# A change to a kernel

A Trainium2 kernel in Tile. Each change is traced through the code before it is run; then its result is given, and at the end why.

## The inputs

From the reference program:

~~~python
D_MODEL = 1024
BATCH = 1
SEQ = 1024
DEPTH = 1
DEC_BATCH = 1
DEC_SEQ = 1024
PAST_LEN = 128
HEAD_DIM = 64
A_HEADS = 8
A_KV = 2
B_HEADS = 8
B_KV = 2
A_WIDTH = A_HEADS * HEAD_DIM
B_WIDTH = B_HEADS * HEAD_DIM
WINDOW = 128
BLOCK = 128
N_META = 16
GRID_W = 64
ROPE_THETA = 10000.0
LN_EPS = 1e-5
RMS_EPS = 1e-6
NEG_INF = -1e30
ALPHA = (2.0 * DEPTH) ** 0.25
BETA = (8.0 * DEPTH) ** -0.25
IN_SPLITS = (A_HEADS * HEAD_DIM, A_KV * HEAD_DIM, A_KV * HEAD_DIM, A_WIDTH,
             B_HEADS * HEAD_DIM, B_KV * HEAD_DIM, B_KV * HEAD_DIM, B_WIDTH,
             D_MODEL, D_MODEL)
D_IN = sum(IN_SPLITS)
kernel_name = "hybrid_window_axial_gqa_encoder"
_drawn_inputs = setup_inputs
def setup_inputs(seed: int = 0) -> dict:
    key = jax.random.key(seed)
    ks = jax.random.split(key, 13)
    f32 = jnp.float32
    return {
        "x_prompt": jax.random.normal(ks[0], (BATCH, SEQ, D_MODEL), f32),
        "x_sample": jax.random.normal(ks[1], (DEC_BATCH, DEC_SEQ, D_MODEL), f32),
        "meta_tokens": jax.random.normal(ks[2], (N_META, D_MODEL), f32),
        "w_in": jax.random.normal(ks[3], (DEPTH, D_MODEL, D_IN), f32) * D_MODEL ** -0.5,
        "attn_a_sink": jax.random.normal(ks[4], (DEPTH, A_HEADS), f32) * 0.5,
        "q_norm_b": 1.0 + 0.02 * jax.random.normal(ks[5], (DEPTH, HEAD_DIM), f32),
        "k_norm_b": 1.0 + 0.02 * jax.random.normal(ks[6], (DEPTH, HEAD_DIM), f32),
        "w_branch_a": jax.random.normal(ks[7], (DEPTH, A_WIDTH, D_MODEL), f32) * (A_WIDTH ** -0.5 * BETA),
        "w_branch_b": jax.random.normal(ks[8], (DEPTH, B_WIDTH, D_MODEL), f32) * (B_WIDTH ** -0.5 * BETA),
        "w_out": jax.random.normal(ks[9], (DEPTH, D_MODEL, D_MODEL), f32) * (D_MODEL ** -0.5 * BETA),
        "ln_gain": 1.0 + 0.02 * jax.random.normal(ks[10], (DEPTH, D_MODEL), f32),
        "ln_bias": 0.02 * jax.random.normal(ks[11], (DEPTH, D_MODEL), f32),
    }
def setup_inputs(seed=0):
    import zlib
    import numpy as np
    out = dict(_drawn_inputs(seed))
    spreads = {}
    factors = {'meta_tokens': 8.0,
     'w_in': 4.794,
     'attn_a_sink': 8.0,
     'q_norm_b': 8.0,
     'k_norm_b': 8.0,
     'w_branch_a': 5.43,
     'w_branch_b': 8.0,
     'w_out': 4.8,
     'ln_gain': 2.919,
     'ln_bias': 2.83}
    for name, (base, spread) in spreads.items():
        noise = np.random.default_rng([zlib.crc32(name.encode()), seed]).standard_normal(out[name].shape)
        drawn = base * np.exp(spread * noise) if base else spread * noise
        out[name] = __import__('jax').numpy.asarray(drawn.astype(out[name].dtype))
    for name, factor in factors.items():
        out[name] = (out[name] * factor).astype(out[name].dtype)
    return out
~~~

## The kernel

This version passes the check below. Parts that the changes do not touch are left out, as marked.

~~~python
from contextlib import ExitStack
import heapq
import math
import re
from types import SimpleNamespace
import numpy as np
import concourse.bass as bass
from concourse import mybir
from concourse._compat import with_exitstack
F32 = mybir.dt.float32
F32R = mybir.dt.float32r
BF16 = mybir.dt.bfloat16
# ... lines 13 to 15 left out
AX = mybir.AxisListType
PSUM = bass.MemoryType.PSUM
DRAM = bass.MemoryType.DRAM
P = 128
D = 1024
S = 1024
NT = S // P
KT = D // P
HD = 64
NH = 8
# ... lines 26 to 36 stand in the diff
    "act": {"pe": 0.28, "act": 0.13, "dve": 0.15, "pool": 0.18, "dma": 0.18},
    "dve": {"pe": 0.26, "act": 0.13, "dve": 0.13, "pool": 0.16, "dma": 0.15},
    "pool": {"pe": 0.15, "act": 0.08, "dve": 0.09, "pool": 0.1, "dma": 0.15},
}
# ... lines 41 to 55 stand in the diff
COL = {"qa": 0, "ka": 512, "za": 768, "qb": 1280, "kb": 1792, "zb": 2048, "ga": 2560, "gb": 3584}
def constants():
    def table(pos, dim):
        inv = (np.float32(10000.0) ** (-np.arange(0, dim, 2, dtype=np.float32) / np.float32(dim))).astype(np.float32)
        ang = pos.astype(np.float32)[:, None] * inv[None]
        return np.cos(ang), np.sin(ang)
    def ta(pos):
        c, s = table(pos, 64)
        return np.stack([np.concatenate([c, c], 1), np.concatenate([-s, s], 1)], 1)
    def tb(row, col):
        cr, sr = table(row, 32)
        cc, sc = table(col, 32)
        return np.stack([np.concatenate([cr, cr, cc, cc], 1), np.concatenate([-sr, sr, -sc, sc], 1)], 1)
    tok = np.arange(S)
    meta = np.arange(NM)
    tiles = lambda t: np.ascontiguousarray(t.reshape(NT, P, 2, HD).transpose(1, 0, 2, 3)).astype(np.float32)
    c = {}
    c["rope_a"] = tiles(ta(tok + NM))
    c["rope_b"] = tiles(tb(tok // 64, tok % 64))
    c["rope_ma"] = ta(meta).astype(np.float32)
    c["rope_mb"] = tb(meta - NM, meta - NM).astype(np.float32)
# ... lines 77 to 89 stand in the diff
    def __init__(self, buf, shape, dims, box, steps=()):
        self.buf, self.shape, self.dims, self.box, self.steps = buf, tuple(shape), dims, box, steps
    def _with(self, shape, dims, box, *step):
        return View(self.buf, shape, dims, box, self.steps + (step,))
    def __getitem__(self, idx):
        full = idx if isinstance(idx, tuple) else (idx,)
        full += (slice(None),) * (len(self.shape) - len(full))
        shape, dims, box = [], [], list(self.box)
        for i, n, r in zip(full, self.shape, self.dims):
            one = not isinstance(i, slice)
            l, h, _ = (i, i + 1, 1) if one else i.indices(n)
            if r is not None:
                box[r] = (box[r][0] + l, box[r][0] + h)
            if not one:
                shape.append(h - l)
                dims.append(r)
        return self._with(shape, dims, box, "__getitem__", (idx,), {})
    def rearrange(self, pattern, **sizes):
        left, right = (re.findall(r"\([^)]*\)|\S+", side) for side in pattern.split("->"))
        size, dim = dict(sizes), {}
        for group, n, r in zip(left, self.shape, self.dims):
            names = group.strip("()").split()
            known = [size[k] for k in names if k in size]
            for k in names:
                size.setdefault(k, n // math.prod(known))
                dim[k] = r if len(names) == 1 else None
        groups = [g.strip("()").split() for g in right]
        return self._with([math.prod(size[k] for k in g) for g in groups],
                          [dim[g[0]] if len(g) == 1 else None for g in groups], self.box, "rearrange", (pattern,), sizes)
    def bitcast(self, dtype):
        return self._with(self.shape, self.dims, self.box, "bitcast", (dtype,), {})
    def unsqueeze(self, i):
        put = lambda t, v: (*t[:i], v, *t[i:])
        return self._with(put(self.shape, 1), put(self.dims, None), self.box, "unsqueeze", (i,), {})
    def to_broadcast(self, shape):
        return self._with(shape, [None] * len(shape), self.box, "to_broadcast", (shape,), {})
# ... lines 126 to 132 left out
        self.make, self.space, self.real, self.uses, self.before, self.ring = make, space, None, [], (), None
# ... lines 134 to 140 left out
        self.plan, self.real, self.id = plan, real, name
    def __getattr__(self, name):
        return lambda *a, **k: self.plan.record(self, name, a, k)
class Plan:
    def __init__(self, nc):
        self.ops, self.rings, self.key = [], {}, 0.0
        self.engines = [Engine(self, e, n) for e, n in
                        ((nc.tensor, "pe"), (nc.scalar, "act"), (nc.vector, "dve"), (nc.gpsimd, "pool"), (nc.sync, "dma"))]
        self.free = {e.id: 0.0 for e in self.engines}
        self.bus, self.tables = 0.0, None
    def tile(self, pool, shape, dtype, tag=None, name=None, bufs=1, space="sbuf"):
        name = name or tag
        buf = Buf(lambda: pool.tile(shape, dtype, name=name, **({"tag": tag, "bufs": bufs} if tag else {})), space)
        if tag is None:
            buf.real = buf.make()
        else:
            ring = buf.ring = self.rings.setdefault((id(pool), tag), [])
            buf.tag = tag
            ring.append(buf)
            for o in ring[-1 - bufs:-bufs]:
                o.over = True
            buf.before = [u[0] for o in ring[-1 - bufs:-bufs] + ring[-2 - bufs:-1 - bufs] for u in o.uses]
        return View(buf, shape, range(len(shape)), [(0, n) for n in shape])
    def record(self, eng, name, a, k):
# ... lines 165 to 170 left out
        for v in views:
            assert not v.buf.over, "the slot of a tile is given away before its last use"
            w = any(v is o for o in outs)
            bank = v.buf.space == "psum"
# ... lines 175 to 203 left out
    def issue(self):
# ... lines 205 to 217 left out
        for _ in self.ops:
            t, e = min((self.free[e] if ready[e] else max(self.free[e], wait[e][0][0]), e)
                       for e in self.free if ready[e] or wait[e])
            while wait[e] and wait[e][0][0] <= t:
# ... lines 222 to 247 left out
def encoder(ctx, tc, d, out):
# ... lines 249 to 251 left out
    dma = nc.sync.dma_start
    act = nc.scalar.activation
    tt = nc.vector.tensor_tensor
    ptt = nc.gpsimd.tensor_tensor
    mm = nc.tensor.matmul
    def pool(name, bufs, stack=ctx, space="sbuf", **k):
# ... lines 258 to 263 left out
    dram = pool("scratch", 1, space="dram")
    wp = pool("w", 1)
    xp = pool("x", 2)
# ... lines 267 to 271 left out
    ysc = [[dram.tile([P, 4, P], F32, name=f"ysc{b}_{i}") for i in range(2 * NT)] for b in range(2)]
# ... lines 273 to 276 left out
    def bank(tag, bufs, n=512):
        return ps_b.tile([P, n], F32, tag=tag, bufs=bufs)
    def rsqrt_steps(pool, x, n, rows, tag):
        y = pool.tile([P, n], F32, tag=tag + "y", name=tag + "y")[:rows]
        a = pool.tile([P, n], F32, tag=tag + "a", name=tag + "a")[:rows]
        ts, stt = nc.vector.tensor_scalar, nc.vector.scalar_tensor_tensor
# ... lines 283 to 303 left out
    def weight(pool, src, kt, tag, sub=None):
        cols = src.shape[1]
        hi = pool.tile([P, kt, cols], F32R, tag=tag + "h")
        lo = pool.tile([P, kt, cols], F32R, tag=tag + "l")
# ... lines 308 to 313 left out
        return (hi, lo), [lambda k=k, o=o: piece(k, o) for o in range(0, cols, n) for k in range(kt)]
# ... lines 315 to 319 left out
    def x_tile():
        return [xp.tile([P, KT, P], F32R, tag="x" + e) for e in "hl"]
    def load_x(src, x=None, k0=0, sub=None):
        hi, lo = x = x or x_tile()
        for k in range(0, src.shape[1], 4):
            f = xp.tile([P, 4, P], F32, tag="xf", bufs=XF)
# ... lines 326 to 345 left out
    def rope(pool, b, src, tab, nh, rows, tags):
        t1, t2, o = (pool.tile([P, nh, HD], F32, tag=tag, name="rope_" + tag, bufs=n)[:rows] for tag, n in tags)
        C, Sn = tab
        tt(out=t1, in0=src, in1=C.unsqueeze(1).to_broadcast([rows, nh, HD]), op=ALU.mult)
        nb, w = (1, 32) if b == 0 else (2, 16)
        s4 = src.rearrange("p h (b s w) -> p h b s w", b=nb, s=2)
        o4 = t2.rearrange("p h (b s w) -> p h b s w", b=nb, s=2)
# ... lines 353 to 358 left out
        def finish(rstd=None):
            if rstd is None:
                ptt(out=o, in0=t1, in1=t2, op=ALU.add)
            else:
                tt(out=o, in0=t1, in1=rstd.unsqueeze(2).to_broadcast([rows, nh, HD]), op=ALU.mult)
            return o
        return finish
    def rms_steps(pool, src, nh, rows, tag):
        sq = pool.tile([P, nh, HD], F32, tag=tag + "s", name=tag + "sq", bufs=1)[:rows]
        act(sq, src, AF.Square)
        ms = pool.tile([P, nh], F32, tag=tag + "ms", name=tag + "ms")[:rows]
        rstd, steps = rsqrt_steps(pool, ms, nh, rows, tag)
        steps = [lambda: nc.vector.reduce_sum(out=ms, in_=sq, axis=AX.X),
                 lambda: nc.vector.tensor_scalar(out=ms, in0=ms, scalar1=1.0 / HD, scalar2=1e-6, op0=ALU.mult, op1=ALU.add)] + steps
# ... lines 373 to 375 left out
    def gates(x, i, c, w, bank_, pool_, tag=("sg", 2), later=None):
        pg = bank(*bank_)
        project(pg, x, w, KT, 0, 512)
        sg = pool_.tile([P, 512], F32, tag=tag[0], name="sg", bufs=tag[1])
        def store(src=sg):
            act(sg, src, AF.Sigmoid)
            dma(gsc[i][c], sg)
        if later is None:
            store(pg)
        else:
            act(sg, pg, AF.Copy)
            later.append(store)
    GATE = [COL[n] + h for h in (0, 512) for n in ("ga", "gb")]
    ac_ctx, first = ExitStack(), ExitStack()
    ac = pool("ac", 1, ac_ctx)
    ws = pool("ws", 1, first)
    wk = pool("wk1", 2, first)
    stage = lambda: wk.tile([P, 512], F32, tag="wf", bufs=WF1)
# ... lines 394 to 400 left out
    ident = load(const, "ident", [P, P], d["ident"])
    def rope_tile(b):
        return ac.tile([P, NT, 2, HD], F32, tag=f"rope{b}", bufs=1)
    def fold(o, src, g):
        rows, nt = src.shape[0], src.shape[1]
        ptt(out=o[:, :, 0], in0=src[:, :, 0], in1=g[:rows].unsqueeze(1).to_broadcast([rows, nt, HD]), op=ALU.mult)
        g4 = g[:rows].rearrange("p (b s w) -> p b s w", b=2, s=2)
        for t in range(nt):
            s4 = src[:, t, 1].rearrange("p (b s w) -> p b s w", b=2, s=2)
            o4 = o[:, t, 1].rearrange("p (b s w) -> p b s w", b=2, s=2)
            for s in range(2):
                ptt(out=o4[:, :, s], in0=s4[:, :, s], in1=g4[:, :, 1 - s], op=ALU.mult)
        return o
    gains = ac.tile([P, 2, HD], F32, name="gains")
    for i, n in enumerate(("qg", "kg")):
        dma(gains[:, i], d[n].to_broadcast([P, HD]))
    rope_a = rope_tile(0)
    dma(rope_a, d["rope_a"])
# ... lines 419 to 429 stand in the diff
        rstd, steps = rms_steps(wk, kps[1], NKV, rows, "rq")
        rotated = [rope(wk, b, kps[b], tabs[b], NKV, rows, (ROPE_TAGS, (("ra1", 1), ("ra2", 1), ("rao", 2)))[b]) for b in range(2)]
        act(vs[:, :, :, 0:64], vps, AF.Copy)
        tt(out=vs[:, :, :, 64:128], in0=vps, in1=vs[:, :, :, 0:64].bitcast(F32), op=ALU.subtract)
# ... lines 434 to 440 stand in the diff
        act(s1[up, :, 0], tr[up], AF.Copy)
        act(s1[up, :, 1], tr[dn], AF.Copy)
        act(s1[dn, :, 1], tr[dn], AF.Copy)
        tt(out=s1[dn, :, 0], in0=tr[up], in1=s1[up, :, 0].bitcast(F32), op=ALU.subtract)
        tt(out=s1[dn, :, 1], in0=tr[dn], in1=s1[dn, :, 1].bitcast(F32), op=ALU.subtract)
    def meta():
        xm = xp.tile([P, KT, NM], F32, tag="xf", name="xm", bufs=XF)
        dma(xm, d["metat"])
        rope_m = [load(ac, "rope_ma", [NM, 1, 2, HD], d["rope_ma"].unsqueeze(1)),
                  load(ac, "rope_mb", [NM, 1, 2, HD], d["rope_mb"].unsqueeze(1))]
        fold(rope_m[1], rope_m[1], gains[:, 1])
        xm_ = [wk.tile([P, KT, NM], F32R, tag="xm" + e, bufs=1) for e in "hl"]
        nc.vector.tensor_copy(xm_[0], xm)
        tt(out=xm_[1], in0=xm, in1=xm_[0].bitcast(F32), op=ALU.subtract)
        psm = misc()[:NM]
        project(psm, xm_, wkv, KT, 0, 512)
# ... lines 457 to 497 stand in the diff
    for i in range(2 * NT):
        g, t = i // NT, i % NT
        nx = x
        ps = misc()
        keep_x(x, i)
        project(ps, x, wkv, KT, 0, 512)
        if i + 1 < 2 * NT:
            nx = load_x(d["xt"][i + 1]) if i else x1
# ... lines 506 to 517 stand in the diff
        if i >= 2 * NT - 2:
            late.append(x)
        else:
            gates(x, i, 0, wg[0], ("pj", 1), wk)
        if i == 2:
            meta()
            attention_constants()
        if i == 4:
            w[0, 0] = load_weight(wp, w_in(COL["qa"]), KT, "w0")
        x = nx
    gates(late[0], 2 * NT - 2, 0, wg[0], ("pj", 1), wk)
    early = kept_x(0)
    gates(late[1], 2 * NT - 1, 0, wg[0], ("o", 1), wk)
    plan.issue()
    first.close()
# ... lines 533 to 562 stand in the diff
        ps = []
        def fetch():
            blk["x"] = early if (b, g, t) == (0, 0, 0) else kept_x(g * NT + t)
        def fill(which, i):
            if i == 0:
                ps.append(bank("o" if which and (b, g, t) == (0, 0, 0) else "pj", 1))
            xh, xl = blk["x"]
            wh, wl = w[b, which]
            mm(ps[-1], lhsT=xh[:, i], rhs=wh[:, i], start=i == 0, stop=False)
            mm(ps[-1], lhsT=xh[:, i], rhs=wl[:, i], start=False, stop=False)
            mm(ps[-1], lhsT=xl[:, i], rhs=wh[:, i], start=False, stop=i == KT - 1)
        def rotate():
            q3 = ps[0].rearrange("p (h e) -> p h e", h=NH)
            if b:
                blk["rstd"], blk["steps"] = rms_steps(wk, q3, NH, P, "rq")
            blk["rot"] = rope(wk, b, q3, (rqs[b][:, t, 0], rqs[b][:, t, 1]), NH, P, ROPE_TAGS)
        def rotated():
            blk["q"] = blk["rot"](blk.get("rstd")).rearrange("p h e -> p (h e)")
        def silu():
            z = blk["z"] = wk.tile([P, 512], F32, tag="z", name="z")
            act(z, ps[1], AF.Tanh, scale=0.5)
            nc.vector.scalar_tensor_tensor(out=z, in0=z, scalar=1.0, in1=ps[1], op0=ALU.add, op1=ALU.mult)
        at(t0 - 0.7 * ln, fetch, ("fetch", b))
        for k in range(KT):
            at(t0 + 0.5 + k * (ln * 0.7 - 0.5) / KT, lambda k=k: fill(0, k), ("fillq", b))
            at(t0 + ln + 0.2 + k * ln * 0.8 / KT, lambda k=k: fill(1, k), ("fillz", b))
        at(t0 + ln * 0.7 + 0.1, rotate, "rotate")
        if b:
            for i in range(13):
                at(t0 + ln * 0.7 + 1.0 + 0.35 * i, lambda i=i: blk["steps"][i](), ("rotated", b))
            at(t0 + ln * 0.7 + 6.0, rotated, ("rotated", b))
# ... lines 594 to 770 stand in the diff
    rqs = [rope_a, rope_bq]
    def weight_b(i, t0):
        c = COL[("qb", "zb")[i]]
        pieces = []
        def piece(k):
            if k == 0:
                w[1, i], pieces[:] = weight(wp, w_in(c), KT, f"w{i}", (None, ptt)[WSUB[i]])
# ... lines 778 to 789 stand in the diff
                if (b, g) == (0, 1) and t == NT - 2:
# ... lines 791 to 801 stand in the diff
        fn()
    plan.key = 1e6
    raw = []
    wg = [load_weight(wp, w_in(GATE[2 + i]), KT, f"w{i}", (None, ptt)[WSUB[2 + i]]) for i in range(2)]
    x = kept_x(0)
    for i in range(2 * NT):
        nx = kept_x(i + 1) if i + 1 < 2 * NT else None
        for c in range(2):
            if i <= GSPLIT:
                gates(x, i, 2 + c, wg[c], ("pj", 1), wk, (ROPE_TAGS + (("rqs", 1),))[2 * i + c], raw)
            else:
                gates(x, i, 2 + c, wg[c], ("st", 2), wk)
        x = nx
        if i == GSPLIT:
            plan.key = 2e6
            for store in raw:
                store()
            plan.issue()
            att.close()
# ... lines 821 to 826 stand in the diff
            wb = [u for u, _ in wb]
        if i > GSPLIT:
            for p in pieces[:2]:
                p()
            pieces = pieces[2:]
    for p in pieces:
        p()
    wo = [load_weight(wp, d["w_out"][:, c * 512:(c + 1) * 512], KT, f"w{c}") for c in range(2)]
    for t, n in zip(lnp, ("ln_gain", "ln_bias")):
        dma(t, d[n].to_broadcast([P, D]))
    def load_y(i):
        y = x_tile()
        for b in range(2):
            load_x(ysc[b][i], y, 4 * b)
        sg = wk.tile([P, 4, 512], F32, tag="sg")
        for c in range(4):
            dma(sg[:, c], gsc[i][c])
        return y, sg
    nxt = load_y(0)
    for i in range(2 * NT):
# ... lines 847 to 854 stand in the diff
        for c in range(4):
            tt(out=sg[:, c], in0=us[c], in1=sg[:, c], op=ALU.mult)
        if i + 1 < 2 * NT:
            nxt = load_y(i + 1)
        dma(xr, d["xtok"][i * P:(i + 1) * P])
# ... lines 860 to 866 stand in the diff
            tr = tr.rearrange("p (c q) -> p c q", c=4)
            act(mh[:, r], tr, AF.Copy)
            tt(out=ml[:, r], in0=tr, in1=mh[:, r].bitcast(F32), op=ALU.subtract)
        stats = wk.tile([P, 2, 6], F32, tag="stats")
        for c in range(2):
            pw = misc()
            project(pw, (mh, ml), wo[c], KT, 0, 512)
            xc = xr[:, c * 512:(c + 1) * 512]
            nc.vector.scalar_tensor_tensor(out=xc, in0=xc, scalar=ALPHA, in1=pw, op0=ALU.mult, op1=ALU.add)
# ... lines 876 to 878 left out
        nc.vector.tensor_scalar(out=mv[:, 1:2], in0=mv[:, 1:2], scalar1=1e-5, scalar2=None, op0=ALU.add)
        stt = nc.vector.scalar_tensor_tensor
        stt(out=xr, in0=xr, scalar=mv[:, 0:1], in1=lnp[0], op0=ALU.subtract, op1=ALU.mult)
        rstd = rsqrt(wk, mv[:, 1:2], 1, P, "ln")
        for c in range(2):
            cs = slice(c * 512, (c + 1) * 512)
            stt(out=xr[:, cs], in0=xr[:, cs], scalar=rstd, in1=lnp[1][:, cs], op0=ALU.mult, op1=ALU.add)
            dma(out[i // NT][0, (i % NT) * P:(i % NT + 1) * P, cs], xr[:, cs])
    plan.issue()
_OUTS = [((1, 1024, 1024), "float32"), ((1, 1024, 1024), "float32")]
def kernel(**inputs):
# ... lines 890 to 893 left out
    a = {n: np.asarray(v) for n, v in inputs.items()}
    xs = np.concatenate([a["x_prompt"][0], a["x_sample"][0]], 0)
    arrs = {
        "xt": xs.reshape(2 * NT, P, KT, P).transpose(0, 3, 2, 1),
        "xtok": xs,
        "metat": a["meta_tokens"].reshape(NM, KT, P).transpose(2, 1, 0),
        "w_in": a["w_in"][0],
        "wkv": np.concatenate([a["w_in"][0][:, c:c + 256] for c in (COL["ka"], COL["kb"])], 1),
        "sink": a["attn_a_sink"],
# ... lines 903 to 913 left out
    for name, v in arrs.items():
        v = np.ascontiguousarray(v)
        arrays[f"in_{name}_dram"] = v
        args[name] = nc.dram_tensor(f"in_{name}_dram", v.shape, _mybir.dt.from_np(v.dtype), kind="ExternalInput").ap()
    outs = []
    for i, (shape, dtype) in enumerate(_OUTS):
        dt = _mybir.dt.from_np(np.dtype(dtype))
        outs.append(nc.dram_tensor(f"out_{i}_dram", shape, dt, kind="ExternalOutput").ap())
# ... lines 922 to 925 left out
~~~

## The check

Each version is built for the chip and then run in the instruction-level simulator with its race detector on. The run must end, and the outputs must be finite and agree with the reference within bounds. A version can fail by a data race, a semaphore race, a deadlock, NaN or inf, wrong values, a read of memory that it has not written, or a refusal by the build. The simulator fills memory that was never written with NaN and refuses most reads of bytes that still belong to an earlier tile. Tile gives a tile its slot at its first write; tiles of one tag take their slots in the order in which the code first writes them, while other ready work may be reordered; a deadlock over slots is found when the kernel is built.

## Change 1, to the kernel above

~~~diff
--- before.py
+++ after.py
@@ -26,11 +26,8 @@
 NKV = 2
 G = 4
 NM = 16
-CK = 512
-NC = S // CK
-CT = CK // P
 XF = 3
-WF, WF1 = 3, 8
+WF1 = 8
 GSPLIT = 1
 DELAY = {
     "pe": {"pe": 0.0, "act": 0.2, "dve": 0.2, "pool": 0.22, "dma": 0.2},
@@ -41,15 +38,17 @@
 TABLES = {AF.Exp: "exp", AF.Tanh: "exp", AF.Sigmoid: "sigmoid"}
 TABLE_LOAD = 1.28
 DMA_ISSUE, DMA_START, DMA_DONE = 0.475, 1.1, 0.9
-PB = (4, 3, 3)
+PB = (7, 3, 3)
+KB = 5
+BC, BR = 348, 116
+NB = 3
 OFF = (3, 3)
 ROPE_TAGS = (("rq1", 1), ("rq2", 1), ("rqo", 2))
-EARLY = (3.7, 10.0)
-LEAD = 4.55
 WSUB = (0, 1, 1, 1)
-BOOST = {"rotate": 12, "silu": 12, ("fillq", 0): 2.3, ("fillz", 0): 0.4, ("max", 0): 1.8, ("maxima", 0): 1.8, ("shift", 1): -1.2,
-         ("scores", 0): 1.3, ("split_p", 1): -0.6, ("values", 0): -4.9, ("scale_z", 0): 4.1}
-POOL_SPLITS = ()
+BOOST = {"rotate": 12, "silu": 12}
+LN = (11.2, 18.0)
+AT = ({"queries": 15.0, "scores": 8.0, "head": 1.0, "exps": 2.0, "part": 2.5},
+      {"queries": 21.0, "scores": 6.0, "head": 4.0, "exps": 1.5, "part": 2.5})
 ALPHA = 2.0 ** 0.25
 SCALE = HD ** -0.5
 NEG = -1e30
@@ -77,13 +76,9 @@
     m = np.zeros((P, 400), np.float32)
     q = np.arange(P)[:, None]
     k = np.arange(P)[None, :]
-    m[:, 0:128] = np.where(k >= q, 0.0, NEG)
-    m[:, 256:384] = np.where(k <= q, 0.0, NEG)
+    m[:, 0:128] = np.where(k >= q, 0.0, -NEG)
+    m[:, 272:400] = np.where(k <= q, 0.0, -NEG)
     c["mask"] = m
-    c["delta"] = -np.eye(NH, dtype=np.float32)
-    o = np.zeros((10, NKV, CK), np.float32)
-    o[:8] = 1.0
-    c["ones"] = o
     c["ident"] = np.eye(P, dtype=np.float32)
     return c
 class View:
@@ -419,11 +414,10 @@
     rope_bk = rope_tile(1)
     dma(rope_bk, d["rope_b"])
     fold(rope_bk, rope_bk, gains[:, 1])
-    scratch = lambda name, shape: [[[dram.tile(shape, F32, name=f"{name}{b}{g}{c}") for c in range(NC)] for g in range(2)]
-                                   for b in range(2)]
-    kd1 = [[[dram.tile([P, NKV, S], F32, name=f"kd1a{g}")] for g in range(2)], scratch("kd1", [P, NKV, CK])[1]]
-    kd2 = scratch("kd2", [74, NKV, CK])
-    vd = scratch("vd", [P, CT, NKV, P])
+    scratch = lambda name, shape: [[dram.tile(shape, F32, name=f"{name}{b}{g}") for g in range(2)] for b in range(2)]
+    kd = scratch("kd", [P, NKV, S])
+    vd = scratch("vd", [S, NKV, P])
+    vmd = dram.tile([NM, 2, NKV, P], F32, name="vmd")
     def keys_values(ps, rows, tabs, s1, vs):
         kps = [ps[:, b * 256:b * 256 + 128].rearrange("p (v e) -> p v e", v=NKV) for b in range(2)]
         vps = ps.rearrange("p (b c) -> p b c", b=2)[:, :, 128:256].rearrange("p b (v e) -> p b v e", v=NKV)
@@ -434,7 +428,7 @@
         for step in steps:
             step()
         kd = [rotated[0](), rotated[1](rstd)]
-        tr = bank("tr", 2)[:, 0:2 * P].rearrange("p (b t) -> p b t", b=2)[:, :, :rows]
+        tr = bank("sx", 3)[:, 0:2 * P].rearrange("p (b t) -> p b t", b=2)[:, :, :rows]
         for b in range(2):
             nc.tensor.transpose(tr[:, b], kd[b].rearrange("p v e -> p (v e)"), ident[:rows, :rows])
         up, dn = slice(0, 64), slice(64, 128)
@@ -457,41 +451,17 @@
         s1 = wk.tile([P, 2, NKV, P], F32R, tag="s1")[:, :, :, :NM]
         sv = wk.tile([P, 2, NKV, P], F32R, tag="sv")[:NM]
         keys_values(psm, NM, [(r[:, 0, 0], r[:, 0, 1]) for r in rope_m], s1, sv)
-        for b in range(2):
-            (k1, k2), v = mk[b], vm[b]
-            for t in (k1, k2, v):
-                nc.vector.memset(t.bitcast(F32), 0.0)
-            nc.vector.memset(k2[64:72, :, 0:NM + 1].bitcast(F32), 1.0)
-            nc.vector.memset(k2[64:74, :, NM:NM + 1].bitcast(F32), 1.0)
-            nc.vector.tensor_copy(k1[:, :, 0:NM], s1[:, b].bitcast(F32))
-            nc.vector.tensor_copy(k2[0:64, :, 0:NM], s1[0:64, b].bitcast(F32))
-            for r in (0, 32):
-                nc.vector.tensor_copy(v[r:r + NM], sv[:, b].bitcast(F32))
-            for g in range(2):
-                for c in range(NC):
-                    dma(kd2[b][g][c][64:74], d["ones"])
-    mk = [(ac.tile([P, NKV, 32], F32R, name=f"mk1{b}"), ac.tile([74, NKV, 32], F32R, name=f"mk2{b}")) for b in range(2)]
-    vm = [ac.tile([64, NKV, P], F32R, name=f"vm{b}") for b in range(2)]
+        nc.vector.tensor_copy(mk, s1[:, :, :, 0:NM].bitcast(F32))
+        dma(vmd, sv.bitcast(F32))
+    mk = ac.tile([P, 2, NKV, NM], F32R, name="mk")
     mask = ac.tile([P, 400], BF16, name="mask")
-    xrow = ac.tile([P, NH], F32, name="xrow")
-    sink8 = ac.tile([P, NH], F32, name="sink8")
-    skh = ac.tile([1, NH], F32R, name="skh")
-    skl = ac.tile([1, NH], F32, name="skl")
-    mbuf = [ac.tile([P, 74], F32, name=f"mbuf{i}") for i in range(3)]
+    nsink = ac.tile([P, NH], F32, name="nsink")
     def attention_constants():
         m = wk.tile([P, 512], F32, tag="sg", name="maskf")[:, 0:400]
         dma(m, d["mask"])
         nc.vector.tensor_copy(mask, m)
-        dma(xrow[64:72], d["delta"])
-        dma(sink8, d["sink"].to_broadcast([P, NH]))
-        nc.vector.tensor_scalar_mul(sink8, sink8, 1.0 / SCALE)
-        nc.vector.tensor_copy(skh, sink8[0:1])
-        tt(out=skl, in0=sink8[0:1], in1=skh.bitcast(F32), op=ALU.subtract)
-        dma(xrow[72:73], skh.bitcast(F32))
-        dma(xrow[73:74], skl)
-        for t in mbuf:
-            nc.vector.memset(t, 0.0)
-            nc.vector.memset(t[:, 72:74], 1.0)
+        dma(nsink, d["sink"].to_broadcast([P, NH]))
+        nc.vector.tensor_scalar_mul(nsink, nsink, -1.0)
     wg = []
     w, late = {}, []
     wg[:] = [load_weight(p_, w_in(c), KT, tag) for p_, tag, c in ((ws, "w3", GATE[0]), (wp, "w1", GATE[1]))]
@@ -506,12 +476,10 @@
         s1 = wk.tile([P, 2, NKV, P], F32R, tag="s1")
         sv = wk.tile([P, 2, NKV, P], F32R, tag="sv")
         keys_values(ps, P, [(r[:, t, 0], r[:, t, 1]) for r in (rope_a, rope_bk)], s1, sv)
-        ch, j = t // CT, t % CT
-        cs = slice(j * P, (j + 1) * P)
+        ts = slice(t * P, (t + 1) * P)
         for b in range(2):
-            dma(kd1[b][g][ch if b else 0][:, :, cs if b else slice(t * P, (t + 1) * P)], s1[:, b].bitcast(F32))
-            dma(kd2[b][g][ch][0:64, :, cs], s1[0:64, b].bitcast(F32))
-            dma(vd[b][g][ch][:, j], sv[:, b].bitcast(F32))
+            dma(kd[b][g][:, :, ts], s1[:, b].bitcast(F32))
+            dma(vd[b][g][ts], sv[:, b].bitcast(F32))
         gates(x, i, 1, wg[1], ("o", 1), wk)
         if i == 2 * NT - 1:
             w[0, 1] = load_weight(wp, w_in(COL["za"]), KT, "w1")
@@ -533,30 +501,44 @@
     att = ExitStack()
     kvp = pool("kv", 3, att, reuse_waits="tile")
     wk = pool("wk", 2, att, reuse_waits="tile")
-    stage = lambda: xp.tile([P, 512], F32, tag="wf", bufs=WF)
+    stage = lambda: xp.tile([P, 4, P], F32, tag="xf", name="wf", bufs=XF).rearrange("p a b -> p (a b)")
     line = []
     def at(time, fn, boost=None):
         line.append((time, len(line), fn, BOOST.get(boost, 0.0)))
     chunks = {}
     def window(t):
         return max(t - 1, 0), min(t + 2, NT)
+    def keys(b, c):
+        if b:
+            n = min(S - c * BC, BC)
+            return [(False, c * BC, n)] + [(True, 0, NM)] * (c == NB - 1)
+        lo, hi = window(c)
+        return [(False, lo * P, (c + 1 - lo) * P), (True, 0, NM)] + [(False, (c + 1) * P, P)] * (hi > c + 1)
+    def rows(b, c):
+        return sum(n for *_, n in keys(b, c)) // (4 if b == 0 else 3) if b == 0 or c < NB - 1 else BR
     def chunk(b, g, e, c):
         if (b, g, e, c) not in chunks:
-            if e == 2:
-                t = kvp.tile([P, CT, NKV, P], F32R, tag="v", name="v")
-                dma(t.bitcast(F32), vd[b][g][c])
-            elif e == 1:
-                t = kvp.tile([P, NKV, CK], F32R, tag="k2", name="k2")
-                dma(t[0:74].bitcast(F32), kd2[b][g][c])
+            at_ = 0
+            if e:
+                t = kvp.tile([P, 4, NKV, P], F32R, tag="v", name="v", bufs=4)
+                r = rows(b, c)
+                for meta_, i, m in keys(b, c):
+                    while m:
+                        j, o = divmod(at_, r)
+                        k, w = (m // r * r, m // r) if o == 0 and m >= r else (min(m, r - o), 1)
+                        src = vmd[0:NM, b] if meta_ else vd[b][g]
+                        dst = t[o:o + k // w, j:j + w].bitcast(F32)
+                        dma(dst, src[i:i + k].rearrange("(w p) v e -> p w v e", w=w))
+                        at_, i, m = at_ + k, i + k, m - k
             else:
-                t = kvp.tile([P, NKV, CK], F32R, tag="k1", name="k1", bufs=4)
-                if b:
-                    dma(t.bitcast(F32), kd1[1][g][c])
-                else:
-                    lo, hi = window(c)
-                    n = (hi - lo) * P
-                    dma(t[:, :, 0:n].bitcast(F32), kd1[0][g][0][:, :, lo * P:hi * P])
-                    nc.gpsimd.tensor_copy(t[:, :, n:n + NM], mk[0][0][:, :, 0:NM].bitcast(F32))
+                t = kvp.tile([P, NKV, 400], F32R, tag="k", name="k", bufs=KB)
+                for meta_, i, m in keys(b, c):
+                    o = t[:, :, at_:at_ + m]
+                    if meta_:
+                        nc.gpsimd.tensor_copy(o, mk[:, b].bitcast(F32))
+                    else:
+                        dma(o.bitcast(F32), kd[b][g][:, :, i:i + m])
+                    at_ += m
             chunks[b, g, e, c] = t
         return chunks[b, g, e, c]
     def block_proj(b, g, t, blk, t0, ln):
@@ -594,177 +576,130 @@
         else:
             at(t0 + ln * 0.7 + 0.5, rotated, ("rotated", b))
         at(t0 + ln + ln * 0.8 + 0.2, silu, "silu")
+    up, dn = slice(0, 64), slice(64, 128)
+    def queries(kvh, blk, s):
+        tr = bank("tr", 1).rearrange("p (c q) -> p c q", c=4)[:, 0:2]
+        for c in range(2):
+            nc.tensor.transpose(tr[:, c], blk["q"][:, (2 * kvh + c) * P:(2 * kvh + c + 1) * P], ident)
+        q1 = s["q1"] = wk.tile([P, 512], F32R, tag="q1", name="q1", bufs=3)
+        q2 = s["q2"] = wk.tile([P, 512], F32R, tag="q2", name="q2", bufs=3)
+        nc.gpsimd.memset(q2[dn].bitcast(F32), 0.0)
+        q1p = q1.rearrange("p (c s q) -> p c s q", c=2, s=2)
+        q2p = q2.rearrange("p (c s q) -> p c s q", c=2, s=2)
+        act(q1p[up, :, 0], tr[up], AF.Copy, scale=-SCALE)
+        act(q1p[dn, :, 1], tr[dn], AF.Copy, scale=-SCALE)
+        act(q1p[dn, :, 0], tr[up], AF.Copy, scale=-SCALE)
+        act(q1p[up, :, 1], tr[dn], AF.Copy, scale=-SCALE)
+        for i, r in enumerate((up, dn)):
+            nc.vector.scalar_tensor_tensor(out=q2p[up, :, i], in0=tr[r], scalar=-SCALE, in1=q1p[r, :, i].bitcast(F32),
+                                           op0=ALU.mult, op1=ALU.subtract)
+    def gather(s):
+        o4 = s["o"].rearrange("p (a s q) -> p a s q", a=2, s=2)
+        oc = wk.tile([P, 2, P], F32, tag="oc", name="oc", bufs=1)
+        yu = s["yu"] = wk.tile([P, 2, P], F32, tag="yu", name="yu", bufs=1)
+        act(oc[up], o4[dn, :, 0], AF.Copy)
+        act(oc[dn], o4[up, :, 1], AF.Copy)
+        tt(out=yu[up], in0=o4[up, :, 0], in1=oc[up], op=ALU.add)
+        tt(out=yu[dn], in0=o4[dn, :, 1], in1=oc[dn], op=ALU.add)
+    def scale_z(kvh, blk, s):
+        rs = s["rs"][:, :, 0]
+        nc.vector.reciprocal(rs, rs)
+        zr = s["zr"] = wk.tile([P, G, HD], F32, tag="zr", name="zr", bufs=1)
+        ptt(out=zr, in0=blk["z"].rearrange("p (h e) -> p h e", h=NH)[:, kvh * G:(kvh + 1) * G],
+            in1=rs.unsqueeze(2).to_broadcast([P, G, HD]), op=ALU.mult)
+    def gate(b, g, t, kvh, s):
+        tr = bank("tr", 1)
+        for c in range(2):
+            nc.tensor.transpose(tr[:, c * P:(c + 1) * P], s["zr"][:, 2 * c:2 * c + 2].rearrange("p h e -> p (h e)"), ident)
+        y = wk.tile([P, 2, P], F32, tag="y", name="y")
+        nc.vector.scalar_tensor_tensor(out=y, in0=tr[:, 0:256].rearrange("p (c q) -> p c q", c=2), scalar=0.5,
+                                       in1=s["yu"], op0=ALU.mult, op1=ALU.mult)
+        dma(ysc[b][g * NT + t][:, 2 * kvh:2 * kvh + 2], y)
     def unit(b, g, t, kvh, blk, t0, ln):
-        key_chunk = lambda e, c: chunk(b, g, e, c)
-        nr = 74 if b == 0 else 72
-        nm = NM + 1 if b == 0 else NM
-        tiles = list(range(NT)) if b else [j for j in (t - 1, t, t + 1) if 0 <= j < NT]
-        ns = len(tiles) + 1
-        par = (2 * (NT * (2 * b + g) + t) + kvh) % 3
-        s = {}
-        up, dn = slice(0, 64), slice(64, 128)
-        def queries():
-            s["mx"] = wk.tile([P, 2, G], F32, tag="mx", name="mx")
-            tr = bank("tr", 2).rearrange("p (c q) -> p c q", c=4)[:, 0:2]
-            for c in range(2):
-                nc.tensor.transpose(tr[:, c], blk["q"][:, (2 * kvh + c) * P:(2 * kvh + c + 1) * P], ident)
-            q1 = s["q1"] = wk.tile([P, 512], F32R, tag="q1", name="q1", bufs=3)
-            q2 = s["q2"] = wk.tile([P, 512], F32R, tag="q2", name="q2", bufs=3)
-            q1p = q1.rearrange("p (c s q) -> p c s q", c=2, s=2)
-            q2p = q2.rearrange("p (c s q) -> p c s q", c=2, s=2)
-            act(q1p[up, :, 0], tr[up], AF.Copy)
-            act(q1p[dn, :, 1], tr[dn], AF.Copy)
-            act(q1p[dn, :, 0], tr[up], AF.Copy)
-            act(q1p[up, :, 1], tr[dn], AF.Copy)
-            tt(out=q2p[up, :, 0], in0=tr[up], in1=q1p[up, :, 0].bitcast(F32), op=ALU.subtract)
-            tt(out=q2p[up, :, 1], in0=tr[dn], in1=q1p[dn, :, 1].bitcast(F32), op=ALU.subtract)
-        def maxima_a(h2):
-            mx = s["mx"]
-            lo, hi = window(t)
-            n = (hi - lo) * P
-            ww = n + NM
-            m0 = 0 if t > 0 else P
-            sx = bank("sx", 1, 1024).rearrange("p (h k) -> p h k", h=2)
-            for h in range(2):
-                mm(sx[:, h, 0:ww], lhsT=s["q1"][:, (h2 + h) * P:(h2 + h + 1) * P], rhs=key_chunk(0, t)[:, kvh, 0:ww],
-                   start=True, stop=True)
-            for h in range(2):
-                junk = wk.tile([P, 400], BF16, tag="junk", name="junk", bufs=1)
-                wm = n if t == NT - 1 else ww
-                nc.vector.tensor_tensor_reduce(
-                    out=junk[:, 0:wm], in0=sx[:, h, 0:wm], in1=mask[:, m0:m0 + wm], op0=ALU.add, op1=ALU.max,
-                    scale=1.0, scalar=-3e38, accum_out=mx[:, 0, h2 + h:h2 + h + 1])
-            if t == NT - 1:
-                nc.vector.reduce_max(out=mx[:, 1, h2:h2 + 2], in_=sx[:, :, n:ww], axis=AX.X)
-                if h2:
-                    tt(out=mx[:, 0], in0=mx[:, 0], in1=mx[:, 1], op=ALU.max)
-        def maxima_b(h):
-            mx, q_h = s["mx"], s["q1"][:, h * P:(h + 1) * P]
-            sx = bank("sx", 1, 1024)
-            for c in range(NC):
-                mm(sx[:, c * 512:(c + 1) * 512], lhsT=q_h, rhs=key_chunk(0, c)[:, kvh], start=True, stop=True)
-            nc.vector.reduce_max(out=mx[:, 0, h:h + 1], in_=sx, axis=AX.X)
-        def maxima_meta():
-            mx = s["mx"]
-            trm = bank("tr", 2)[:, 0:G * NM].rearrange("p (h m) -> p h m", h=G)
-            for i in range(G):
-                mm(trm[:, i], lhsT=s["q1"][:, i * P:(i + 1) * P], rhs=mk[b][0][:, kvh, 0:NM], start=True, stop=True)
-            nc.vector.reduce_max(out=mx[:, 1], in_=trm, axis=AX.X)
-        def maxima():
-            mx = s["mx"]
-            tt(out=mbuf[par][:, 64 + kvh * G:64 + (kvh + 1) * G], in0=mx[:, 0],
-               in1=mx[:, 1] if b else sink8[:, kvh * G:(kvh + 1) * G], op=ALU.max)
-        def shift():
-            q2 = s["q2"]
-            tr = bank("tr", 2)[0:74, 0:P]
-            nc.tensor.transpose(tr, mbuf[par], ident)
+        cs = list(range(NB)) if b else [t]
+        n = [sum(m for *_, m in keys(b, c)) for c in cs]
+        r = rows(b, t if b == 0 else 0)
+        np_ = [-(-m // r) for m in n]
+        parts = [(i, j) for i, m in enumerate(np_) for j in range(m)]
+        m0 = 0 if t > 0 else P
+        heads = slice(kvh * G, (kvh + 1) * G)
+        s = {"p": {}, "part": {}}
+        def scores(h):
+            if h == 0:
+                s["mn"] = wk.tile([P, G, NB], F32, tag="mn", name="mn", bufs=4)
+                s["nb"] = wk.tile([P, G], F32, tag="nb", name="nb", bufs=4)
+                s["rs"] = wk.tile([P, G, NB], F32, tag="rs", name="rs", bufs=4)
+            s["sx", h] = []
+            for i, c in enumerate(cs):
+                sx = bank("sx", 3)[:, 0:n[i]]
+                s["sx", h].append(sx)
+                k = chunk(b, g, 0, c)[:, kvh, 0:n[i]]
+                for q in "q1", "q2":
+                    mm(sx, lhsT=s[q][:, h * P:(h + 1) * P], rhs=k, start=q == "q1", stop=q == "q2")
+            for i, sx in enumerate(s["sx", h]):
+                mn = s["mn"][:, h, i:i + 1]
+                if b:
+                    nc.vector.tensor_reduce(out=mn, in_=sx, op=ALU.min, axis=AX.X)
+                else:
+                    p = s["p"][h, 0] = wk.tile([P, 400], F32, tag=f"p{h if h < 3 else kvh}", name="p", bufs=PB[0])
+                    nc.vector.tensor_tensor_reduce(
+                        out=p[:, 0:n[i]], in0=sx, in1=mask[:, m0:m0 + n[i]], op0=ALU.add, op1=ALU.min,
+                        scale=1.0, scalar=3e38, accum_out=mn)
+        def shift(h):
+            mn, nb, stt = s["mn"], s["nb"], nc.vector.scalar_tensor_tensor
+            if b:
+                stt(out=nb[:, h:h + 1], in0=mn[:, h, 0:1], scalar=mn[:, h, 1:2], in1=mn[:, h, 2:3], op0=ALU.min, op1=ALU.min)
+            elif h == 1 or h == 3:
+                hs = slice(h - 1, h + 1)
+                tt(out=nb[:, hs], in0=mn[:, hs, 0], in1=nsink[:, kvh * G + h - 1:kvh * G + h + 1], op=ALU.min)
+        def exps(h):
+            for i, sx in enumerate(s["sx", h]):
+                if b:
+                    s["p"][h, i] = wk.tile([P, 400], F32, tag=f"p{i}", name="p", bufs=PB[0])
+                p = s["p"][h, i][:, 0:n[i]]
+                act(p, sx if b else p, AF.Exp, scale=-1.0, bias=s["nb"][:, h:h + 1], accum_out=s["rs"][:, h, i:i + 1])
+        def sinks():
+            se = wk.tile([P, G], F32, tag="se", name="se")
+            ptt(out=se, in0=s["nb"], in1=nsink[:, heads], op=ALU.subtract)
+            act(se, se, AF.Exp)
+            ptt(out=s["rs"][:, :, 0], in0=s["rs"][:, :, 0], in1=se, op=ALU.add)
+        def sums():
+            for i in (1, 2):
+                ptt(out=s["rs"][:, :, 0], in0=s["rs"][:, :, 0], in1=s["rs"][:, :, i], op=ALU.add)
+        def part(k):
+            i, j = parts[k]
+            m = min(r, n[i] - j * r)
+            st = bank("st", 2)[0:m]
             for h in range(G):
-                act(q2[64:nr, h * P:(h + 1) * P], tr[64:nr], AF.Copy, scale=xrow[64:nr, kvh * G + h:kvh * G + h + 1])
-        def scores(i):
-            j = NT if i == 0 else tiles[i - 1]
-            m = 32 if i == 0 else P
-            if i == 0:
-                k1, k2 = (k[0:r, kvh] for k, r in zip(mk[b], (P, nr)))
-            else:
-                part = lambda c, o: c[:, kvh, o * P:(o + 1) * P]
-                k1 = part(key_chunk(0, j // CT), j % CT) if b else part(key_chunk(0, t), j - window(t)[0])
-                k2 = part(key_chunk(1, j // CT), j % CT)[0:nr]
-            pst = bank("st", 2)[0:m]
-            mm(pst, lhsT=k1, rhs=s["q1"], start=True, stop=False)
-            mm(pst, lhsT=k2, rhs=s["q2"][0:nr], start=False, stop=True)
-            p = wk.tile([P, 512], F32, tag="p", name="p", bufs=PB[0])[0:m]
-            ph = wk.tile([P, 512], F32R, tag="ph", name="ph", bufs=PB[1])
-            s[i] = [p, ph]
-            act(p, pst, AF.Exp, scale=SCALE)
-            if b == 0 and i and j != t:
-                sg = 1 if j < t else -1
-                p3 = p.rearrange("p (h q) -> p h q", h=G)
-                nc.gpsimd.affine_select(out=p3, in_=p3, pattern=[[0, G], [-sg, P]], base=0,
-                                        channel_multiplier=sg, compare_op=ALU.is_ge, fill=0.0)
-            else:
-                act(ph[0:m], pst, AF.Exp, scale=SCALE)
-        def split_p(i):
-            p, ph = s[i]
-            j = NT if i == 0 else tiles[i - 1]
-            if i == 0:
-                tt(out=ph[32:64], in0=p, in1=ph[0:32].bitcast(F32), op=ALU.subtract)
-                return
-            if b == 0 and j != t:
-                nc.vector.tensor_copy(ph, p)
-            pl = wk.tile([P, 512], F32R, tag="pl", name="pl", bufs=PB[2])
-            (ptt if b and i in POOL_SPLITS else tt)(out=pl, in0=p, in1=ph.bitcast(F32), op=ALU.subtract)
-            s[i].append(pl)
-        def sums(i):
-            p = s[i][0]
-            if i == 0:
-                return
-            if i == 2:
-                s["acc"] = wk.tile([P, 512], F32, tag="acc", name="acc")
-                ptt(out=s["acc"], in0=s[1][0], in1=p, op=ALU.add)
-                ptt(out=s["acc"][0:nm], in0=s["acc"][0:nm], in1=s[0][0][0:nm], op=ALU.add)
-            elif i > 2:
-                ptt(out=s["acc"], in0=s["acc"], in1=p, op=ALU.add)
-        def values(i):
-            if i == 0:
+                nc.tensor.transpose(st[:, h * P:(h + 1) * P], s["p"][h, i][:, j * r:j * r + m], ident)
+            ph = wk.tile([P, 512], F32R, tag="ph", name="ph", bufs=PB[1])[0:m]
+            pl = wk.tile([P, 512], F32R, tag="pl", name="pl", bufs=PB[2])[0:m]
+            s["part"][k] = ph, pl
+            act(ph, st, AF.Copy)
+            tt(out=pl, in0=st, in1=ph.bitcast(F32), op=ALU.subtract)
+        def values(k):
+            if k == 0:
                 s["o"] = bank("o", 1)
-                mm(s["o"], lhsT=vm[b][:, kvh], rhs=s[0][1][0:64], start=True, stop=False)
-                return
-            _, ph, pl = s[i]
-            vt = key_chunk(2, tiles[i - 1] // CT)[:, tiles[i - 1] % CT, kvh]
-            mm(s["o"], lhsT=vt, rhs=ph, start=False, stop=False)
-            mm(s["o"], lhsT=vt, rhs=pl, start=False, stop=i == ns - 1)
-        def gather():
-            o4 = s["o"].rearrange("p (a s q) -> p a s q", a=2, s=2)
-            oc = wk.tile([P, 2, P], F32, tag="oc", name="oc", bufs=1)
-            yu = s["yu"] = wk.tile([P, 2, P], F32, tag="yu", name="yu", bufs=1)
-            act(oc[up], o4[dn, :, 0], AF.Copy)
-            act(oc[dn], o4[up, :, 1], AF.Copy)
-            tt(out=yu[up], in0=o4[up, :, 0], in1=oc[up], op=ALU.add)
-            tt(out=yu[dn], in0=o4[dn, :, 1], in1=oc[dn], op=ALU.add)
-        def row_sums():
-            rs = s["rs"] = wk.tile([P, G], F32, tag="rs", name="rs")
-            tr = bank("tr", 2)
-            for h in range(G):
-                nc.tensor.transpose(tr[:, h * P:(h + 1) * P], s["acc"][:, h * P:(h + 1) * P], ident)
-            nc.vector.reduce_sum(out=rs, in_=tr.rearrange("p (h q) -> p h q", h=G), axis=AX.X)
-        def scale_z():
-            rs = s["rs"]
-            nc.vector.reciprocal(rs, rs)
-            zr = s["zr"] = wk.tile([P, G, HD], F32, tag="zr", name="zr", bufs=1)
-            ptt(out=zr, in0=blk["z"].rearrange("p (h e) -> p h e", h=NH)[:, kvh * G:(kvh + 1) * G],
-                in1=rs.unsqueeze(2).to_broadcast([P, G, HD]), op=ALU.mult)
-        def gate():
-            tr = bank("tr", 2)
-            for c in range(2):
-                nc.tensor.transpose(tr[:, c * P:(c + 1) * P], s["zr"][:, 2 * c:2 * c + 2].rearrange("p h e -> p (h e)"), ident)
-            y = wk.tile([P, 2, P], F32, tag="y", name="y")
-            nc.vector.scalar_tensor_tensor(out=y, in0=tr[:, 0:256].rearrange("p (c q) -> p c q", c=2), scalar=0.5,
-                                           in1=s["yu"], op0=ALU.mult, op1=ALU.mult)
-            dma(ysc[b][g * NT + t][:, 2 * kvh:2 * kvh + 2], y)
-        slot = ln / ns
-        lead = LEAD
-        e = t0 - EARLY[b]
-        if b:
-            at(e - 13.4, queries, ("queries", b))
-            for h in range(G):
-                at(e - 11.2 + 1.4 * h, lambda h=h: maxima_b(h), ("max", b))
-            at(e - 9, maxima_meta, ("maxima_meta", b))
-        else:
-            at(e - 12.5, queries, ("queries", b))
-            at(e - 10.3, lambda: maxima_a(0), ("max", b))
-            at(e - 8.3, lambda: maxima_a(2), ("max", b))
-        at(e - 6.3, maxima, ("maxima", b))
-        at(e - 5.5, shift, ("shift", b))
-        for i in range(ns):
-            ti = t0 + i * slot
-            at(ti - lead, lambda i=i: scores(i), ("scores", b))
-            at(ti - lead + 1.0, lambda i=i: split_p(i), ("split_p", b))
-            at(ti - lead + 1.05, lambda i=i: sums(i), ("sums", b))
-            at(ti, lambda i=i: values(i), ("values", b))
-        at(t0 + ln - slot + 0.45, gather, ("gather", b))
-        at(t0 + ln + 1.4, row_sums, ("row_sums", b))
-        at(t0 + ln + 2.4, scale_z, ("scale_z", b))
-        at(t0 + ln + 5.0, gate, ("gate", b))
+            i, j = parts[k]
+            m = min(r, n[i] - j * r)
+            v = chunk(b, g, 1, cs[i])[0:m, j, kvh]
+            for e, p in enumerate(s["part"][k]):
+                mm(s["o"], lhsT=v, rhs=p, start=k + e == 0, stop=k + e == len(parts))
+        T = AT[b]
+        at(t0 - T["queries"], lambda: queries(kvh, blk, s), ("queries", b))
+        for h in range(G):
+            th = t0 - T["scores"] - T["head"] * (G - 1 - h)
+            at(th, lambda h=h: scores(h), ("scores", b))
+            at(th + 1.0, lambda h=h: shift(h), ("shift", b))
+            at(th + T["exps"], lambda h=h: exps(h), ("exps", b))
+        at(t0 - T["scores"] + 4.0, sums if b else sinks, ("sums", b))
+        slot = ln / len(parts)
+        for k in range(len(parts)):
+            at(t0 + k * slot - T["part"], lambda k=k: part(k), ("part", b))
+            at(t0 + k * slot, lambda k=k: values(k), ("values", b))
+        at(t0 + ln - slot + 0.45, lambda: gather(s), ("gather", b))
+        at(t0 + ln + 2.4, lambda: scale_z(kvh, blk, s), ("scale_z", b))
+        at(t0 + ln + 5.0, lambda: gate(b, g, t, kvh, s), ("gate", b))
     rope_bq = rope_tile(1)
     dma(rope_bq, d["rope_b"])
     fold(rope_bq, rope_bq, gains[:, 0])
@@ -778,12 +713,12 @@
             pieces[k]()
         for k in range(KT):
             at(t0 + 0.9 * k, lambda k=k: piece(k))
-    clock, last = 0.0, 10.3
+    clock, last = 0.0, LN[0]
     for b in range(2):
         for g in range(2):
             for t in range(NT):
                 blk = {}
-                ln = 16.0 if b or (g == 1 and t == NT - 1) else 10.3
+                ln = LN[b or g == 1 and t == NT - 1]
                 block_proj(b, g, t, blk, clock - min(3, 2.6 + 0.2 * t if b > g else 3) * last, last)
                 for kvh in range(NKV):
                     unit(b, g, t, kvh, blk, clock + kvh * ln, ln)
@@ -791,11 +726,10 @@
                     weight_b(0, clock - 3.0)
                     weight_b(1, clock + 2 * ln - 11)
                 nb, ng = (b, g + 1) if g == 0 else (b + 1, 0)
-                if nb < 2:
-                    for e in range(3):
-                        for c in range(NC):
-                            if t == NT - 1 and (c == 0 or e == 0 and nb):
-                                at(clock + 0.1 * e + 0.2 * c, lambda e=e, c=c, nb=nb, ng=ng: chunk(nb, ng, e, c))
+                if nb < 2 and t == NT - 1:
+                    for e in range(2):
+                        for c in range(NB if nb else 2):
+                            at(clock + ln * ((0, 0.1, 1), (0, 1.4, 1.75))[e][c], lambda e=e, c=c, nb=nb, ng=ng: chunk(nb, ng, e, c))
                 clock, last = clock + 2 * ln, ln
     for time, _, fn, boost in sorted(line, key=lambda e: e[:2]):
         plan.key = time - boost
@@ -821,6 +755,7 @@
             ac_ctx.close()
             wd = pool("wd", 1, reuse_waits="tile")
             wk = pool("wk3", 2, reuse_waits="tile")
+            stage = lambda: wk.tile([P, 512], F32, tag="wf", bufs=4)
             wb = [weight(wd, d[n], 4, n) for n in ("wba", "wbb")]
             lnp = [wk.tile([P, D], F32, name=n, bufs=1) for n in ("ln_gain", "ln_bias")]
             pieces = [p for _, ps in wb for p in ps]
@@ -847,8 +782,7 @@
         y, sg = nxt
         mh, ml = (wk.tile([P, KT, P], F32R, tag="m" + e, bufs=1) for e in "hl")
         xr = wk.tile([P, D], F32, tag="xr")
-        sx = bank("sx", 1, 1024)
-        us = [bank("pj", 1), bank("o", 1), sx[:, 0:512], sx[:, 512:1024]]
+        us = [bank("pj", 1), bank("o", 1), bank("sx", 3), bank("sx", 3)]
         for c in range(4):
             half, b = c // 2, c % 2
             project(us[c], [t[:, 4 * b:4 * b + 4] for t in y], wb[b], 4, half * 512, 512)
@@ -860,7 +794,7 @@
         for half in range(2):
             m = sg[:, 2 * half]
             ptt(out=m, in0=m, in1=sg[:, 2 * half + 1], op=ALU.add)
-            tr = bank("tr", 2)
+            tr = bank("tr", 1) if half else bank("sx", 3)
             for c in range(4):
                 nc.tensor.transpose(tr[:, c * P:(c + 1) * P], m[:, c * P:(c + 1) * P], ident)
             r = slice(4 * half, 4 * half + 4)
~~~

### Trace

1. Hunks in order.
   - Constants: `PB=(7,3,3)`, `KB`, `BC`, `BR`, `NB`, `LN` and `AT` are new, `BOOST` is cut, and `WF` goes.
   - Mask: the signs flip and the right block moves to columns 272:400.
   - DRAM scratch becomes `kd`, `vd`, `vmd`. `keys_values` transposes into tag "sx" (3 banks).
   - `meta` and `attention_constants`: `mk` is one tile, `nsink` is new, `mbuf` and `xrow` go.
   - The main loop stores whole `ts` slices. `stage` now uses tag "xf".
   - `keys` and `rows` are new and `chunk` is rewritten, with tags "k" (5) and "v" (4).
   - `unit` is rewritten: query-major scores, tiles `mn`, `nb`, `rs`, tags p0 to p2, transposes into "st", and `values`.
   - The driver times use `LN`. The tail gets its own `stage`, and its changed banks come from "sx" and "tr".

2. PSUM: pj 1, o 1, sx 3, tr 1 and st 2 are eight 2 KiB banks, the whole of PSUM. Before it was 1 + 1 + 2 + 2 + 2. A `sx` score tile has at most 400 columns, under 512, so each matmul output stays in one bank.

3. Mask. For t=0, `keys(0,0)` gives 128 own keys, 16 meta and 128 next, n=272, with m0=128. Columns 128:256 and 256:272 are zero and 272:400 hold k<=q. For t=3, n=256+16+128=400 with m0=0, so 0:128 holds k>=q. For t=7, n=256+16=272, columns 0:272. All three line up with the key order.

4. Value blocks, b=0, t=0: r=272//4=68.
   - The first run m=128 gives k=68 at j=0, then 60 at j=1, o=0.
   - Meta at position 128 has j=1, o=60, so 8 rows, then 8 rows at j=2, o=0.
   - The next 128 start at j=2, o=8: 60, then 68 at j=3. The total is 272.
   - For b=1, c=0: 348 rows with r=116, so w=3, k=348 and one DMA to `t[0:116, 0:3]`.
   - For b=1, c=2: n=328, so 232 (w=2), then 96, then meta 16 at o=96 (room 20). The sum is 344 = 2*116+112.
   - `part` uses `m = min(r, n[i] - j * r)`, which gives 112 for the last. Every row that is read has been loaded.

5. Queries: is the low half right? A key tile has the high part in `up` and the low part in `dn`. q1 carries the high query in both halves. `nc.gpsimd.memset(q2[dn].bitcast(F32), 0.0)` clears the lower half of q2 and `q2p[up]` gets the residue. The product is qh*kh + qh*kl + ql*kh. GpSimd touches only SBUF here. The `scalar_tensor_tensor` has one PSUM input and one SBUF input, so the one-PSUM-input limit in the Trainium skill's "PSUM — Partial Sum Buffer" holds.

6. Sign algebra: scores are x = -SCALE*q.k, and `exp(-x + nb)` with nb = min(x, -sink) is the usual shifted exponential. Masked entries have x near 1e30 and end at 0. `se = exp(nb - nsink)` is exp(sink - max). The formula is sound provided that `nb` is written before the exponentials use it.

7. Does `shift` come before `exps` for b=0? The writer is:
   `elif h == 1 or h == 3: ... tt(out=nb[:, hs], ...)`.
   So `shift(0)` records nothing. Column 0 of `nb` is written only by `shift(1)`, and column 2 only by `shift(3)`. The reader is `bias=s["nb"][:, h:h + 1]` in `exps(h)`.
   - AT[0] has scores 8.0, head 1.0 and exps 2.0, and the first unit has t0 = 0.0 (`clock` 0.0, kvh 0).
   - th(0) = -11, th(1) = -10, th(2) = -9, th(3) = -8.
   - shift(0) is at -10, shift(1) at -9, shift(2) at -8, shift(3) at -7.
   - exps(0) is at -9, exps(1) at -8, exps(2) at -7, exps(3) at -6.
   Two ties of a reader with its writer appear: exps(0) with shift(1) at -9, and exps(2) with shift(3) at -7. These numbers are exact in floating point.

8. How are ties broken? `line.append((time, len(line), fn, ...))` and `sorted(line, key=lambda e: e[:2])` use insertion order. The loop over h appends scores(0), shift(0), exps(0), scores(1), shift(1), exps(1). So exps(0) has the smaller index and runs before shift(1). Could the boost rescue it? BOOST now has only "rotate" and "silu", and the sort does not use the boost in any case. It changes `plan.key` only.

9. What follows from that order? `fn()` runs exps(0) first, so `plan.record` sees the ACTIVATE that reads `nb[:, 0:1]` before any recorded write to that tile. A dependency can be drawn only on uses already recorded, and there is none. Part of `record` and `issue` is left out, but `issue` ranks recorded operations; no printed line makes a reader depend on a later writer. `s["nb"]` comes fresh from `wk.tile(... tag="nb", bufs=4)` in scores(0), and nothing initialises it. `wk` is the new pool made after `first.close()`. Thus the first unit takes its bias from bytes its tile never wrote, for head 0 and again for head 2. Head 1 (exps at -8, shift at -9) and head 3 are in order.

10. Other units: the recorded time is `(t0 - 8) - head*(3-h)` plus 1 or 2, so rounding might separate a tie either way in units with fractional t0. The first unit alone decides. For b=1, every `shift(h)` is at th+1.0, exps at th+1.5, and shift writes `nb[:, h:h + 1]` itself, so that branch is ordered.

11. Remaining order, b=0: queries at -15 precede scores(0) at -11. `sinks` at -4 follows exps(3) at -6, and part(0) at -2.5 follows both. For b=1: queries -21, scores(0) -18, exps(3) -4.5, part(0) -2.5, sums -2. No fault there.

12. Accumulation in `values`: `start=k + e == 0` holds only for the first matmul. `stop=k + e == len(parts)` needs k=len-1 and e=1, so it is the last one only. The group is sound.

13. Meta: `dma(vmd, sv.bitcast(F32))` has shape [16, 2, 2, 128] on both sides. `mk` [P,2,NKV,16] matches `s1[:, :, :, 0:NM]`. Both are recorded at i == 2, before the attention chunks.

14. Weighing: the one fault found is certain on every schedule, because it lies in the recorded program order of the very first attention unit. The expected form is a read of a tile with no earlier write, caught as unwritten or stale bytes. NaN spreading through the exponentials is the next most likely face, and wrong values come after that. The forecast is a failure by a read before any write of `nb`.

Verdict before the run: it reads memory that it has not written, or goes out of bounds (chance of passing: 4 in 100).

### Result

The version read memory that it had not written, or went out of bounds.

~~~text
RuntimeError: Attempt to read data for sbuf tensor nb_2967 (id: 396) accessed memory that's potentially conflicting with
  - wf_678 (line 148, id: 98)
~~~

## Trying a fix

Steps 7 to 9 found this fault. `nb_2967` is a `s["nb"]` tile, read by `exps` as bias before `shift` writes its columns; `wf_678` is the earlier tile, likely weight staging, whose bytes it meets. The repair must record `exps(0)` after `shift(1)`, and `exps(2)` after `shift(3)`.

~~~diff
--- before.py
+++ after.py
@@ -48,5 +48,5 @@
 BOOST = {"rotate": 12, "silu": 12}
 LN = (11.2, 18.0)
-AT = ({"queries": 15.0, "scores": 8.0, "head": 1.0, "exps": 2.0, "part": 2.5},
+AT = ({"queries": 15.0, "scores": 8.0, "head": 1.0, "exps": 2.5, "part": 2.5},
       {"queries": 21.0, "scores": 6.0, "head": 4.0, "exps": 1.5, "part": 2.5})
 ALPHA = 2.0 ** 0.25
~~~

In every b=0 unit, `exps(0)` and `exps(2)` now come 0.5 after the `shift` that fills their column, far beyond rounding. `exps(3)` at -5.5 still precedes `sinks` at -4 and `part(0)` at -2.5. No tile is made in the b=0 `exps`, so tile order and space stay as they were, and b=1 is untouched. What remains is a fault further on, in the value blocks or the tail, that the stopped run never reached. Chance of passing: 85 in 100.

The patched version passed the check.

The pass confirms that recording the reader later cures the fault; the patched version was not run on a chip. The patch changes when operations are recorded and adds no wait by hand. It gives up half a unit of lead before `sinks` and `part(0)`, also for heads 1 and 3, which were already in order. Another place to mend is the `th + 1.0` of `shift`, where a smaller offset above zero would also break the ties.

## Why change 1 failed

The planner records callbacks in the order of `sorted(line, key=lambda e: e[:2])`, so a tie in time goes to the earlier `at` call, and a reader recorded first cannot wait for its writer. Before the change the times kept these roles apart: for b=0 `shift` stood at t0 - 9.2 and its first reader, `scores(0)`, at t0 - 4.55.

A chip would be harmed (not run). In the first unit, the exponentials of heads 0 and 2 would use leftover bytes as their shift, while `sinks` uses the correct `nb`, so numerator and sink term disagree for those heads.

The trace in hindsight. The forecast was right, and by the real cause. Steps 7 and 8 decided it: their times recount correctly, and the tie rule follows from the printed `sorted` call.

Step 9 rested partly on the left-out parts of `record` and `issue`. The message bears it out: the read met bytes of an earlier tile. Step 14's first choice, stale or unwritten bytes over NaN, is confirmed too. The value-block layout, mask columns and accumulation flags stand unchanged in the patched version, whose pass raises no objection to them.

To carry over. Where callbacks are sorted by computed time and one reads what another writes, compute the time of each reader and of the call that really writes what it reads (here one call for a pair of heads), and resolve ties by insertion order.
